# A change to a kernel

A Trainium2 kernel in raw Bass. Each change is traced through the code before it is run; then its result is given, and at the end why.

## The inputs

From the reference program:

~~~python
D_MODEL = 1024
BATCH = 1
SEQ = 256
DEPTH = 2
SSM_HEAD_DIM = 64
SSM_HEADS = D_MODEL // SSM_HEAD_DIM
SSM_WIDTH = SSM_HEADS * SSM_HEAD_DIM
SSM_GROUPS = 2
SSM_STATE = 128
SSM_CONV = 7
SSM_CHUNK = 128
ATTN_HEAD_DIM = 64
ATTN_HEADS = D_MODEL // ATTN_HEAD_DIM
ATTN_KV_HEADS = ATTN_HEADS // 4
ATTN_WIDTH = ATTN_HEADS * ATTN_HEAD_DIM
KV_WIDTH = ATTN_KV_HEADS * ATTN_HEAD_DIM
WINDOW = 128
ATTN_BLOCK = 128
KEY_SPAN = ATTN_BLOCK + 2 * WINDOW
REL_BUCKETS = 32
REL_MAX_DIST = 128
MIX_WIDTH = SSM_WIDTH + ATTN_WIDTH
D_FF = 256 * ((8 * D_MODEL // 3 + 255) // 256)
FFN_CONV = 3
NORM_EPS = 1e-6
BC_WIDTH = SSM_GROUPS * SSM_STATE
CONV_CH = SSM_WIDTH + 2 * BC_WIDTH
Z_END = SSM_WIDTH
XBC_END = Z_END + CONV_CH
DT_END = XBC_END + 2 * SSM_HEADS
Q_END = DT_END + ATTN_WIDTH
K_END = Q_END + KV_WIDTH
IN_COLS = K_END + KV_WIDTH
DEPTH_2 = 4
N_MIXERS = 4
N_CONV_LAYERS = (DEPTH_2 + 3) // 4
N_HGRN_LAYERS = (DEPTH_2 + 2) // 4
N_MLSTM_LAYERS = (DEPTH_2 + 1) // 4
def setup_inputs(seed=0):
    out = dict(first_inputs(seed))
    for name, value in second_inputs(seed + 1).items():
        if name != "x":
            out[name + "_2"] = value
    return out
def setup_inputs(seed=0):
    import zlib
    import numpy as np
    out = dict(_drawn_inputs(seed))
    spreads = {}
    factors = {'conv_b': 3.465,
     'attn_sink': 8.0,
     'ffn_conv_b': 7.838,
     'ffn_conv_b_2': 6.284,
     'cc_b_pw1_2': 8.0,
     'cc_dw_b_2': 7.736,
     'cc_ln_g_2': 5.485,
     'cc_ln_b_2': 8.0,
     'cc_b_pw2_2': 3.581,
     'hg_lb_logits_2': 8.0,
     'hg_norm_g_2': 8.0,
     'ml_conv_b_2': 8.0,
     'ml_w_gates_2': 6.057,
     'ml_norm_g_2': 7.621,
     'ml_skip_2': 8.0}
    for name, (base, spread) in spreads.items():
        noise = np.random.default_rng([zlib.crc32(name.encode()), seed]).standard_normal(out[name].shape)
        drawn = base * np.exp(spread * noise) if base else spread * noise
        out[name] = jnp.asarray(drawn.astype(out[name].dtype))
    for name, factor in factors.items():
        out[name] = (out[name] * factor).astype(out[name].dtype)
    return out
~~~

## The kernel

This version passes the check below. Parts that the changes do not touch are left out, as marked.

~~~python
import itertools
from contextlib import ExitStack
import numpy as np
import concourse.bass as bass
from concourse import mybir
F32 = mybir.dt.float32
I32 = mybir.dt.int32
ALU = mybir.AluOpType
ACT = mybir.ActivationFunctionType
AX = mybir.AxisListType.X
P = 128
T = 256
NT = T // P
D = 1024
KD = D // P
HD = 64
NH = D // HD
GROUPS = 2
# ... lines 19 to 26 left out
SPAN = P + 2 * WINDOW
DFF = 2816
FT = DFF // P
L1, L2 = 2, 4
FFN_TAPS = 3
CC_TAPS = 31
CC_DVE_TILES = 3
# ... lines 34 to 45 left out
ALPHA = (2.0 * L2) ** 0.25
LN_EPS, RMS_EPS = 1e-5, 1e-6
NEG = -1.0e30
BIG = 3.0e38
# ... lines 50 to 69 stand in the diff
    ("ml_conv_w_2", ML_TAPS * IT), ("ml_conv_b_2", IT), ("ml_norm_g_2", IT), ("ml_skip_2", IT),
# ... lines 71 to 77 left out
PAR_BATCHES = -(-PAR_N // P)
EARLY_BATCHES = 2
def row_pieces():
    at = 0
    for name, n in PAR_ROWS:
        r = 0
        while r < n:
            k = min(n - r, P - at % P)
            yield name, r, at, k
# ... lines 87 to 93 stand in the diff
    def __init__(self, sem):
        self.early_rows_in = sem("early_rows_in")
        self.rows_in = sem("rows_in")
        self.x_in = [sem(f"x_in{j}") for j in range(NT)]
        self.small_in = sem("small_in")
# ... lines 99 to 118 left out
        self.cols_act = sem("cols_act")
# ... lines 120 to 124 left out
        self.tail_x = sem("tail_x")
# ... lines 126 to 166 left out
        self.o_read = sem("o_read")
        self.gconv_ready = sem("gconv_ready")
# ... lines 169 to 177 stand in the diff
        self.cu4_in = [sem(f"cu4_in{i}") for i in range(1, KD // 2)]
        self.cv_dve = sem("cv_dve")
# ... lines 180 to 233 left out
def weight_plan(a):
# ... lines 235 to 237 left out
        for src, kt in sources:
# ... lines 239 to 282 left out
    for l in range(L2):
# ... lines 284 to 295 left out
        elif l == 2:
            for c0, name in ((0, "ml_x"), (INNER, "ml_z")):
                for i in range(INNER // UC):
                    job(name, cols(a["ml_w_up_2"][0], c0 + i * UC))
# ... lines 300 to 311 left out
def width(src):
    return min(UC, int(np.prod(src.shape[2:])))
# ... lines 314 to 323 left out
        self.at = {}
    def __call__(self, sem, n=1):
        self.at[sem] = self.at.get(sem, 0) + n
        return self.at[sem]
def build(nc, a, out):
    with ExitStack() as ctx:
        def sb(name, shape, dt=F32):
            return ctx.enter_context(nc.sbuf_tensor("sb_" + name, [P] + shape, dt))
        def sem(name):
# ... lines 333 to 338 stand in the diff
        rel_dram = nc.dram_tensor("rel_scratch", (NH, 2 * T - 1), F32).ap()
# ... lines 340 to 344 left out
        par = sb("par", [PAR_BATCHES * P])
        ident = sb("ident", [P])
# ... lines 347 to 364 left out
        dtb = sb("dtb", [L1])
# ... lines 366 to 372 stand in the diff
        lnp = sb("lnp", [2, 4, KD])
        bmean = sb("bmean", [2 * L2])
# ... lines 375 to 381 left out
        ARENA = 26952
        arena = sb("arena", [ARENA])
        class Place:
            def __init__(self, at=0):
                self.at = at
            def __call__(self, *shape):
                n = int(np.prod(shape))
                v = arena[:, self.at:self.at + n]
                self.at += n
                assert self.at <= ARENA, self.at
# ... lines 392 to 397 left out
        M = [ctx.enter_context(nc.psum_tensor(f"mix_bank{i}", [P, 512], F32)) for i in range(4)]
        s = Signals(sem)
        unit_in = [sem(f"unit_in{i}") for i in range(RING)]
        ada_in = [sem(f"ada_in{i}") for i in range(ADA_RING)]
# ... lines 402 to 410 left out
        scanned_at = ssd.at
# ... lines 412 to 440 left out
        ffn = Place(keep.at)
        fact = ffn(FT, T)
        fraw_at = ffn.at
        fraw = ffn(2, 4, T + FFN_TAPS - 1)
        fcv_at = ffn.at
        fcv = ffn(2, 4, T)
# ... lines 447 to 457 stand in the diff
                return ADA_RING + c % ADA_RING
            if c < ADA_EARLY[layer] or c >= ADA_UNITS - ADA_LATE:
                return 1 + (c + 1) % 2
            return c % ADA_RING
        ada_buffer = [ada_place(layer, c) for layer in range(L2) for c in range(ADA_UNITS)]
        ada_tile = [ada_w[:, b, :, :] if b < ADA_RING else ada_first[:, b - ADA_RING, :, :] for b in ada_buffer]
        ada_before = [max((m for m in range(n) if ada_buffer[m] == b), default=None) for n, b in enumerate(ada_buffer)]
        ada_signal = [b % ADA_RING for b in ada_buffer]
        ada_landed = [16 * ada_signal[:n + 1].count(b) for n, b in enumerate(ada_signal)]
# ... lines 467 to 478 left out
        last_fform = [token_forms(ada_at + 4 * quarter_n * i, kt) for i, kt in enumerate((8, 8, 6))]
# ... lines 480 to 554 left out
        PC = {n: PAR0[n] for n, _ in PAR_ROWS}
# ... lines 556 to 563 left out
        for unit, src, kt in sorted(units, key=lambda u: u[0]):
# ... lines 565 to 593 left out
        for stack, l in fast_stages:
# ... lines 595 to 602 left out
            for made, slots, names in groups:
                seen = [] if slots is not last_slots or made == fast_up(stack, l) else seen
# ... lines 605 to 615 left out
        fast_no = {job[0]: n for n, job in enumerate(fast_jobs)}
        form_no = {unit: n for n, unit in enumerate(fast_units)}
        def form_slot(unit):
            return form_slots[form_no[unit]]
        def form_free(eng, unit):
            before = form_before[form_no[unit]]
            if before is not None:
                eng.wait_ge(s.unit_used, before + 1)
# ... lines 624 to 633 stand in the diff
        def sb_tform_no():
            return tform_no(2, L2 - 1) - 3
# ... lines 636 to 640 left out
        def products(eng, stack, l, i):
            if stack == 1:
                read_out(eng, glu_jobs(1, l)[1][i])
            else:
                eng.wait_ge(s.act_ready, FT // 2 * l + i + 1)
        def spread_pair(eng, i, groups):
            first = max(2 * i, CC_DVE_TILES)
            n = 2 * i + 2 - first
            at = first - CC_DVE_TILES
            for g in groups:
                for r in range(4):
                    eng.dma_start(cc_u4[32 * r:32 * r + 32, at:at + n, g, :],
                                  cc_u[32 * g:32 * g + 32, first:first + n, r:r + CC_U4]).then_inc(s.cu4_in[i - 1], 16)
# ... lines 654 to 705 left out
        def _(pool):
            count = [0]
            def step(ins):
                count[0] += 1
                ins.then_inc(s.pool_step, 1)
                pool.wait_ge(s.pool_step, count[0])
# ... lines 712 to 716 left out
            step(pool.memset(ident[:, :], 1.0))
            select(ident[:, :], [[-1, P]], 0, 1, 0.0)
            pool.affine_select(out=ident[:, :], in_=ident[:, :], compare_op=ALU.is_ge, fill=0.0, base=0,
                               pattern=[[1, P]], channel_multiplier=-1).then_inc(s.const_done, 1)
# ... lines 721 to 728 stand in the diff
                step(pool.memset(pick[32 * g:32 * g + 1, 2, :], 1.0))
            step(pool.tensor_tensor(mask32[:, :], ident[:, 0:32], ident[:, 32:64], ALU.add))
            for g in (2, 3):
                step(pool.tensor_tensor(mask32[:, :], mask32[:, :], ident[:, 32 * g:32 * g + 32], ALU.add))
# ... lines 733 to 742 left out
            step(pool.memset(chunk_keep[:, :].rearrange("p (c t) -> p c t", t=HG_CHUNK)[:, :, 0:1], 0.0))
            select(bwd[:, 0:1], [[0, 1]], -NH, 1, 0.0)
# ... lines 745 to 750 stand in the diff
                    .then_inc(s.small_in, 16)
                pool.dma_start(alog[0:2 * NH, l:l + 1], a["a_log"][l].rearrange("d h -> (d h)").unsqueeze(1))\
                    .then_inc(s.small_in, 16)
                pool.dma_start(sink[:, l, :], a["attn_sink"][l:l + 1, :].to_broadcast([P, NH])).then_inc(s.small_in, 16)
                pool.dma_start(skip_in[:, l, :], a["d_skip"][l:l + 1, :].to_broadcast([P, NH])).then_inc(s.small_in, 16)
            pool.wait_ge(s.const_done, 3)
            pool.wait_ge(s.small_in, 16 * SMALL_LOADS)
# ... lines 758 to 762 left out
            def decay_rows(l, q):
                src = bass.AP(row_dram.tensor, (l * 2 * NH + 4 * q) * T, [[0, P], [NH * T, 2], [1, 4 * T]])
# ... lines 765 to 810 left out
            def tap_loads():
                w = PC["cc_dw_w_2"]
                pool.dma_start(dw_dram[:, 0:CC_TAPS * KD], par[:, w:w + CC_TAPS * KD]).then_inc(s.dw_out, 16)
# ... lines 814 to 816 left out
                for r in range(4):
                    src = bass.AP(dw_dram.tensor, r * KD, [[row, 32], [32 * row, 4], [1, CC_W4]])
                    pool.dma_start(cc_w4[32 * r:32 * r + 32, :, :], src).then_inc(s.dw4_in, 16)
            def tap_weights():
                pool.wait_ge(s.dw4_in, 64)
                for n in range(CC_PE_TILES):
                    m = CC_DVE_TILES + n
                    taps = cc_w4[:, :, m:m + 4 * (CC_ROUNDS - 1) * KD + 1:4 * KD].rearrange("p g j -> p j g")
                    shape = [P, CC_ROUNDS, 4, 32]
# ... lines 826 to 836 stand in the diff
                        pool.wait_ge(s.ho_read, 4)
                    if c == ADA_EARLY[layer]:
                        pool.wait_ge(s.tail_x, 2 * layer + 1)
                        if layer == L2 - 1:
                            gate_loads()
                        if layer == L1 - 1:
                            tap_loads()
                    if c >= 11:
# ... lines 845 to 857 stand in the diff
                for m in range(IT):
# ... lines 859 to 865 left out
            for b in range(2):
                src = bass.AP(ml_dram.tensor, b * 4 * T, [[0, P], [1, 4 * T]])
                pool.dma_start(ml_stab[:, 2 * b:2 * b + 2, :, :].rearrange("p h r t -> p (h r t)"), src)\
                    .then_inc(s.quad_in[b], 16)
            pool.wait_ge(s.tail_x, 11)
            for dst, name in ((fin_g, "post_ln_g_2"), (fin_b, "post_ln_b_2")):
                row = a[name].rearrange("a b c -> (a b) c")[2 * L2 - 1:2 * L2, :]
                pool.dma_start(dst, row.to_broadcast([P, D])).then_inc(s.fin_in, 16)
        @block.tensor
        def _(pe):
            due = Due()
            def parts(job, rhs, ready=None, tokens=False):
# ... lines 878 to 882 left out
                for unit, src, kt in made:
# ... lines 884 to 886 left out
                    for t in range(1 if n < UC else 2):
                        for k in range(kt):
                            if ready and t == 0:
                                ready(k0 + k)
# ... lines 891 to 906 left out
            def run(job, rhs, ready=None, tokens=False):
                fill(parts(job, rhs, ready, tokens))
            def h_tile(k):
# ... lines 910 to 926 stand in the diff
                    pe.wait_ge(bank_read[j % 4], j // 4)
                o = pair(L[j % 4] if bank is None else bank)
# ... lines 929 to 931 left out
                for unit, _, kt in made:
# ... lines 933 to 935 left out
                    order = itertools.product(range(kt), range(2)) if ready else\
                        ((k, t) for t in range(2) for k in range(kt))
                    for k, t in order:
                        if ready and t == 0:
                            ready(k0 + k)
                        mm = pe.matmul(o[:, t, c], w[:, k, t * P:(t + 1) * P], rhs(k0 + k)[:, c],
                                       start=(k0 + k == 0 and t == 0 and (half == 0 or bank is not None)),
# ... lines 943 to 950 left out
            def half_pass(job, rhs, half, ready=None, bank=None, hooks={}):
                for mm in half_steps(job, rhs, half, ready, bank, hooks):
                    pass
                return mm
            def quarter(o, st, mv, first=False):
                n = mv.shape[1]
                for k in range(n):
                    mm = pe.matmul(o, st[:, k, :], mv[:, k, :], start=(first and k == 0), stop=(k == n - 1),
# ... lines 959 to 1058 left out
            def project_tail(jobs_, rhs, norm, ns=1, hook=None):
                tail = jobs_[-ns:]
                for n, job in enumerate(tail):
                    half_pass(job, rhs, 0).then_inc(s.half_done, 1)
                tail_rest(jobs_, rhs, norm, ns, hook)
            def tail_rest(jobs_, rhs, norm, ns=1, hook=None):
                tail = jobs_[-ns:]
                for n, job in enumerate(tail):
                    half_pass(job, rhs, 1, bank=M[2 + n], hooks=join_hooks(norm, jobs_, ns, 0) if n == 0 else {})
                if hook:
                    hook(KD // 2 - 1)
            def heads(jobs_, norm, before, ns, after=None):
                for n, job in enumerate(jobs_[:2]):
                    half_pass(job, h_tile, 0, h_first if n == 0 else None,
                              hooks=join_hooks(norm, before, ns, 1) if n == 0 else {})
                for n, job in enumerate(jobs_[:2]):
                    half_pass(job, h_tile, 1, h_first if n == 0 else None)
                for n, job in enumerate(jobs_[2:]):
                    run(job, h_tile)
                    if after and n:
                        after(n + 2)
            def turn_final(ks, halves):
                for j in halves:
                    for k in ks:
                        bank, first = fin_bank(k, j)
                        mm = pe.transpose(quad(bank)[:, k - first, :], x[:, k, j * P:(j + 1) * P], ident[:, :])
                return mm
            def last_tail(jobs_, rhs):
# ... lines 1087 to 1089 left out
                    read_out(pe, jobs_[3])
                    turn_final((6, 7), (0,)).then_inc(s.fin_turned, 1)
# ... lines 1092 to 1111 stand in the diff
                    if held:
# ... lines 1113 to 1119 stand in the diff
                held, over_h = fast_ups(2, l, before, ns, "mean")
                def over_f(u):
                    return fact[:, 8 * u:min(8 * u + 8, FT), :], last_fform[u], tform_no(2, l, u)
# ... lines 1123 to 1154 left out
                last = l == L2 - 1
# ... lines 1156 to 1160 left out
                def row_of(k):
                    return fact[:, k, :]
                tail = half_steps(d3, row_of, 0)
# ... lines 1164 to 1172 left out
                if last:
                    last_tail(downs, row_of)
                else:
                    tail_rest(downs, row_of, "mean")
            def glu(stack, l, before, ns):
                gates, values, downs = glu_jobs(stack, l)
                if stack == 2 and l >= FAST_FROM:
# ... lines 1180 to 1203 stand in the diff
                    return fact[:, 8 * u:min(8 * u + 8, FT), :], cond_fform[u], tform_no(stack, l, u)
                d0, d1, d2, d3 = downs
                run(d0, row_of, act_first)
                for u in range(3):
                    first_products(d1, u, *over_f(u))
                first_products(d2, 0, *over_f(0))
                for u in range(3):
# ... lines 1211 to 1227 stand in the diff
            pe.wait_ge(s.const_done, 2)
            pe.wait_ge(s.first_w_in, 16)
            pe.transpose(L[1][:, 0:L1 * KD], rows[0:L1 * KD, 0, :], ident[0:L1 * KD, 0:L1 * KD]).then_inc(s.x_turned, 1)
            for j in range(NT):
                pe.wait_ge(s.x_in[j], 16)
                for k in range(KD):
                    mm = pe.transpose(quad(M[k // 2])[:, k % 2 * 2 + j, :], x_tok[:, j, k * P:(k + 1) * P], ident[:, :])
# ... lines 1235 to 1253 left out
            def first_sums():
                pe.wait_ge(s.const_done, 3)
                pe.wait_ge(s.small_in, 16 * SMALL_LOADS)
# ... lines 1257 to 1259 left out
                pe.matmul(M[2][:, 0:2 * L2 * KD], ones[:, :],
# ... lines 1261 to 1638 left out
            def ml_values(i):
# ... lines 1640 to 1649 left out
                for k in range(4):
                    o = pair(M[2 + k // 2])[:, k % 2, :]
                    c0 = (4 * i + k) * P
# ... lines 1653 to 1780 left out
        def _(act):
            due = Due()
            count = [0]
            def step(ins):
                count[0] += 1
                ins.then_inc(s.act_step, 1)
            def settle():
                act.wait_ge(s.act_step, count[0])
# ... lines 1789 to 1793 left out
            def tail_squares(jobs_, ns, half):
                c = slice(half * P, (half + 1) * P)
                if half:
                    act.wait_ge(s.tail_x, due(s.tail_x))
# ... lines 1798 to 1840 left out
            def gate(i):
                act.wait_ge(s.gconv_ready, due(s.gconv_ready))
                act.activation(fcv[:, i % 2, 0:2, :], fcv[:, i % 2, 0:2, :], ACT.Silu).then_inc(s.sg_ready, 1)
# ... lines 1844 to 1954 left out
            step(act.activation(t1[:, 0:4, :].rearrange("p k t -> p (k t)"), x_tok[:, 0, :], ACT.Square,
                                accum_out=ms_tok[:, 0:1]))
            settle()
            act.wait_ge(s.ms_tok, 1)
            act.activation(ms_tok, ms_tok, ACT.Sqrt, scale=1.0 / D, bias=eps[:, 0:1]).then_inc(s.ms_tok, 1)
# ... lines 1960 to 1965 left out
            act.activation(par[:, 0:EARLY_BATCHES * P], L[3][:, 0:EARLY_BATCHES * P], ACT.Copy).then_inc(s.par_cols, 1)
            def later_columns():
                for b in range(4):
# ... lines 1969 to 1971 left out
                    act.activation(par[:, c:c + n], M[b][:, 0:n], ACT.Copy).then_inc(s.par_cols, 1)
            for l in range(L1):
# ... lines 1974 to 1976 left out
                for i, job in enumerate(plan[("xbc", l)]):
# ... lines 1978 to 1980 left out
                    if i:
                        for m in (2 * i - 2, 2 * i - 1):
                            act.wait_ge(s.conv_ready, CT * l + m + 1)
# ... lines 1984 to 1991 stand in the diff
                        step(act.activation(srow[0:32, 1, :], srow[0:32, 1, :], ACT.Exp))
                        settle()
                        act.activation(srow[0:32, 2, :], srow[0:32, 1, :], ACT.Ln, bias=1.0).then_inc(s.lnp_ready, 1)
                for m in (CT - 2, CT - 1):
                    act.wait_ge(s.conv_ready, CT * l + m + 1)
                    act.activation(xbc[:, m, :], xbc[:, m, :], ACT.Silu).then_inc(s.xbc_act, 1)
                if l == 0:
                    act.wait_ge(s.lb_ready, 1)
                    act.activation(lbs, lbs, ACT.Exp).then_inc(s.cols_act, 1)
                def keep_z(i):
                    out_of(plan[("z", l)][i], zs[:, 2 * i:2 * i + 2, :], ACT.Silu)
# ... lines 2003 to 2020 left out
                def keep_q(i):
                    job = plan[("q", l)][i]
                    act.wait_ge(s.unit_used, done_units(job))
                    act.activation(q1[:, 2 * i:2 * i + 2, :], pair(L[job[0] % 4]), ACT.Copy, scale=float(HD) ** -0.5)\
                       .then_inc(bank_read[job[0] % 4], 1)
                def deviations(g):
                    act.wait_ge(s.gstat_ready, GROUPS * l + g + 1)
                    act.activation(std[:, g * T:(g + 1) * T], L[plan[("out1", l)][g][0] % 4][:, T:2 * T], ACT.Sqrt,
                                   scale=float(GROUPS) / D, bias=eps[:, 0:1]).then_inc(s.gstd_ready, 1)
                def softmax(p):
                    b = p % 2
                    act.wait_ge(s.negm_ready, PAIRS * l + p + 1)
                    for e in range(2):
                        for j in range(NT):
                            v = sc[p % 3][:, e, j, :]
                            act.activation(v, v, ACT.Exp, bias=mx[:, 1, b, e, j:j + 1],
                                           accum_out=mx[:, 3, b, e, j:j + 1])
# ... lines 2038 to 2141 left out
            for i, job in enumerate(plan["hg_q"]):
                if i == 2:
                    act.wait_ge(s.b_ready, 2)
                    act.activation(hqs, he, ACT.Exp).then_inc(s.e_ready, 1)
                    act.activation(hks, he, ACT.Exp, scale=-1.0).then_inc(s.e_ready, 1)
# ... lines 2147 to 2160 left out
            for b in range(4):
                act.wait_ge(s.ho_ready, b + 1)
                bank = quad(L[plan["hg_g"][b % 2][0] % 4])
                for q in range(4):
                    step(act.activation(t1[:, 2 * b + q // 2, q % 2 * P:(q % 2 + 1) * P], bank[:, q, :], ACT.Square,
                                        accum_out=hms[:, 4 * b + q:4 * b + q + 1]))
# ... lines 2167 to 2175 left out
            def ml_gate(m):
                act.wait_ge(s.conv_ready, CT * L1 + m + 1)
                act.activation(ml_xc[:, m, :], ml_xc[:, m, :], ACT.Silu).then_inc(s.xbc_act, 1)
# ... lines 2179 to 2315 left out
            def final_squares(ks, j):
# ... lines 2317 to 2319 left out
                act.activation(junk, x_tok[:, j, w], ACT.Square,
                               accum_out=fin_v[:, 3 + ks[0] // 2 - ks[0] // 4, j:j + 1]).then_inc(s.fin_act, 1)
            for turned, ks in ((1, (0, 1, 2, 3)), (2, (4, 5))):
                act.wait_ge(s.fin_turned, turned)
# ... lines 2324 to 2337 left out
        def _(vec):
            due = Due()
            count = [0]
            def step(ins):
                count[0] += 1
                ins.then_inc(s.vec_step, 1)
            def settle():
                vec.wait_ge(s.vec_step, count[0])
            def own(sem, n):
                vec.wait_ge(sem, n)
# ... lines 2348 to 2429 left out
            def gated_tail(jobs_, ns, half, l, which, ms=None):
                c = slice(half * P, (half + 1) * P)
                for n, job in enumerate(jobs_[-ns:]):
# ... lines 2433 to 2436 left out
                    for t in range(2):
# ... lines 2438 to 2442 left out
                        elif t and n == ns - 1:
                            ins.then_inc(s.tail_x, 1)
                        else:
                            step(ins)
            def centre_half(half, v, sum_x, sum_sq):
# ... lines 2448 to 2461 left out
                def scale(k, n):
# ... lines 2463 to 2474 left out
            def post_norm(jobs_, ns, n):
                l, which = n // 2, n % 2
                first = KD // 2 - ns
                for half in range(2):
# ... lines 2479 to 2486 left out
                    else:
                        gated_tail(jobs_, ns, 1, l, which)
                        vec.wait_ge(s.tail_x, due(s.tail_x))
# ... lines 2490 to 2550 left out
            def add_tail(jobs_, ns, half):
                c = slice(half * P, (half + 1) * P)
                for n, job in enumerate(jobs_[-ns:]):
# ... lines 2554 to 2559 left out
                    elif n == ns - 1:
                        ins.then_inc(s.tail_x, 1)
# ... lines 2562 to 2566 left out
            def tap_steps(chains, signals=None):
                taps = len(chains[0][1])
                for j in range(taps):
                    if j:
                        settle()
                    for n, (o, ins_, ws, b) in enumerate(chains):
# ... lines 2573 to 2581 left out
                            step(i)
                    yield
# ... lines 2584 to 2604 stand in the diff
                        ins.then_inc(s.ada_acc, 1)
                ada_n[0] += 1
# ... lines 2607 to 2624 stand in the diff
                settle()
            def pcols(name, at):
                return par[:, PC[name] + at:PC[name] + at + KD]
            def first_columns():
                step(vec.tensor_scalar(lnp[:, 1, 0, :], ada[:, 0, KD:2 * KD], 1.0 / ALPHA, None, ALU.mult))
                step(vec.tensor_copy(lnp[:, 1, 1, :], ada[:, 0, 0:KD]))
                step(vec.tensor_scalar(lnp[:, 1, 2, :], pcols("final_norm_w", 0), ALPHA, None, ALU.mult))
                step(vec.tensor_tensor(lnp[:, 1, 3, :], pcols("cc_b_pw2_2", 0), ada[:, 0, 2 * KD:3 * KD], ALU.mult))
                settle()
            def weight_forms(unit, kt):
# ... lines 2635 to 2640 left out
                own(s.form_first, form_no[unit] + 1)
# ... lines 2642 to 2646 left out
            def row_forms(rows, forms, between=lambda: None):
# ... lines 2648 to 2652 left out
                own(s.tform_ready, due(s.tform_ready, 3) - 1)
# ... lines 2654 to 2708 left out
            def glu(stack, l):
# ... lines 2710 to 2724 left out
                ups = [job for both in zip(gates, values) for job in both]
# ... lines 2726 to 2728 left out
                layer = l if stack == 1 else l + 2
# ... lines 2730 to 2763 left out
                products(vec, stack, l, FT // 2 - 1)
# ... lines 2765 to 2768 left out
                row_forms(fact[:, 16:FT, :], cond_fform[2])
# ... lines 2770 to 2786 left out
                if layer >= 1 and layer < L2 - 1:
                    ada_units(2)
                vec.wait_ge(s.unit_used, done_units(downs[2]))
                if stack == 1:
                    join_plain(downs[2], 2)
# ... lines 2792 to 2798 stand in the diff
                elif stack == 1:
                    first_columns()
# ... lines 2801 to 2807 left out
            def branch_out(name, ns, n, early=(0, 0)):
                norm_columns(n)
                for i, job in enumerate(plan[name][:-ns]):
# ... lines 2811 to 2814 left out
            def fast_glu(l, n):
# ... lines 2816 to 2818 left out
                own(s.pads_ready, due(s.pads_ready))
# ... lines 2820 to 2824 left out
                for i, (g, u) in enumerate(zip(gates, values)):
                    for q, job in ((0, g), (2, u)):
                        if job[0] in fast_no:
                            join_tiles(job, fraw[:, i % 2, q:q + 2, FFN_TAPS - 1:FFN_TAPS - 1 + T])
                        if i < FT // 2 - 1:
# ... lines 2830 to 2856 left out
            vec.tensor_tensor_reduce(out=t1[:, 4:8, :].rearrange("p k t -> p (k t)"), in0=x_tok[:, 1, :],
                                     in1=x_tok[:, 1, :], scale=1.0, scalar=0.0, op0=ALU.mult, op1=ALU.add,
                                     accum_out=ms_tok[:, 1:2]).then_inc(s.ms_tok, 1)
# ... lines 2860 to 2893 left out
            def bounds():
                vec.wait_ge(s.cols_act, 3)
# ... lines 2896 to 2909 left out
            for l in range(L1):
# ... lines 2911 to 2917 left out
                def rates():
                    job = plan[("dt", l)][0]
                    if l == 0:
                        vec.wait_ge(s.small_in, 16 * SMALL_LOADS)
# ... lines 2922 to 2927 left out
                def exponent_rows():
                    if l == 0:
                        vec.wait_ge(s.cols_act, 2)
# ... lines 2931 to 3062 left out
                def logits_of(p):
# ... lines 3064 to 3067 left out
                    for e in range(2):
                        i = p // 4 * 8 + e * 4 + p % 4
                        for j in range(NT):
                            c0 = SPAN - (1 - j) * P - T
# ... lines 3072 to 3444 left out
_INS = """x rel_bias norm1_w w_in conv_w conv_b dt_bias a_log d_skip ssm_norm_w attn_sink
    w_out norm2_w w_up ffn_conv_w ffn_conv_b w_down final_norm_w c_2 ada_w_2 ada_b_2
    post_ln_g_2 post_ln_b_2 ffn_w_up_2 ffn_conv_w_2 ffn_conv_b_2 ffn_w_down_2 cc_w_pw1_2
# ... lines 3448 to 3451 left out
def bucket_onehot():
    rel = np.arange(-(T - 1), T)
    half, exact = BUCKETS // 2, BUCKETS // 4
    n = np.abs(rel)
    nf = np.maximum(n, 1).astype(np.float32)
    far = exact + (np.log(nf / np.float32(exact)) / np.float32(np.log(WINDOW / exact))
                   * np.float32(half - exact)).astype(np.int32)
    bucket = np.where(rel > 0, half, 0) + np.where(n < exact, n, np.minimum(far, half - 1))
    return (np.arange(BUCKETS)[:, None] == bucket[None, :]).astype(np.float32)
def kernel(**inputs):
    import concourse.bacc as bacc
    from concourse.bass_utils import run_bass_kernel_spmd
# ... lines 3464 to 3470 stand in the diff
    build(nc, aps, out)
    r = run_bass_kernel_spmd(nc, [arrays], core_ids=[0])
    return r.results[0]["out"]
~~~

## The check

Each version is built for the chip and then run in the instruction-level simulator with its race detector on. The run must end, and the outputs must be finite and agree with the reference within bounds. A version can fail by a data race, a semaphore race, a deadlock, NaN or inf, wrong values, a read of memory that it has not written, or a refusal by the build. The simulator fills memory that was never written with NaN and refuses most reads of bytes that still belong to an earlier tile.

## Change 1, to the kernel above

~~~diff
--- before.py
+++ after.py
@@ -50,20 +50,18 @@
 UC = 256
 RING = 5
 ADA_RING = 3
-ADA_COLS_AT_ONCE = 4 * UC
 PAIRS = NH // 2
 ADA_COLS = 6 * D // P
 ADA_UNITS = 6 * D // UC
 ADA_EARLY = (8, 8, 7, 8)
 ADA_LATE = 4
-ADA_LAG = 4
 FAST_FROM = 2
 FAST_VALUES = {1: ((1, 2, 3, 4, 5, 6, 7, 8, 9),) * L1, 2: ((1, 3, 5, 7, 9), (2, 4, 6, 8))}
 FORMS = 3
 PAR_ROWS = [
     ("norm1_w", L1 * KD), ("conv_w", L1 * SSM_TAPS * CT), ("conv_b", L1 * CT), ("ssm_norm_w", L1 * KD),
     ("norm2_w", L1 * KD), ("ffn_conv_w", L1 * FFN_TAPS * FT), ("ffn_conv_b", L1 * FT), ("final_norm_w", KD),
-    ("c_2", KD), ("ada_b_2", L2 * ADA_COLS), ("post_ln_g_2", L2 * 2 * KD), ("post_ln_b_2", L2 * 2 * KD),
+    ("ada_b_2", L2 * ADA_COLS), ("post_ln_g_2", L2 * 2 * KD), ("post_ln_b_2", L2 * 2 * KD),
     ("ffn_conv_w_2", L2 * FFN_TAPS * 2 * FT), ("ffn_conv_b_2", L2 * 2 * FT),
     ("cc_b_pw1_2", 2 * KD), ("cc_dw_w_2", CC_TAPS * KD), ("cc_dw_b_2", KD), ("cc_ln_g_2", KD),
     ("cc_ln_b_2", KD), ("cc_b_pw2_2", KD), ("hg_lb_logits_2", L2 * KD), ("hg_norm_g_2", 1),
@@ -87,7 +85,7 @@
             at, r = at + k, r + k
 EARLY_LOADS = sum(at < EARLY_BATCHES * P for _, _, at, _ in row_pieces())
 ROW_LOADS = sum(at >= EARLY_BATCHES * P for _, _, at, _ in row_pieces())
-SMALL_LOADS = 2 + 4 * L1
+SMALL_LOADS = 3 + 4 * L1
 LATE_LOADS = 2 + 3
 GATE_LOADS = 3 * BLK
 class Signals:
@@ -169,9 +167,8 @@
         self.sg_ready = sem("sg_ready")
         self.act_ready = sem("act_ready")
         self.ada_acc = sem("ada_acc")
-        self.ada_summed = sem("ada_summed")
-        self.ada_copied = sem("ada_copied")
-        self.ada_turned = sem("ada_turned")
+        self.c_out = sem("c_out")
+        self.c_in = sem("c_in")
         self.dw_out = sem("dw_out")
         self.dw4_in = sem("dw4_in")
         self.dw4_made = sem("dw4_made")
@@ -333,6 +330,7 @@
             return ctx.enter_context(nc.semaphore(name))
         plan = weight_plan(a)
         jobs = [j for phase in plan.values() for j in phase]
+        c_dram = nc.dram_tensor("c_scratch", (P, KD), F32).ap()
         row_dram = nc.dram_tensor("row_scratch", (L1, 2 * NH, T), F32).ap()
         ml_dram = nc.dram_tensor("gate_scratch", (ML_HEADS, 2 * T), F32).ap()
         dw_dram = nc.dram_tensor("taps_scratch", (P, (CC_TAPS + 1) * KD), F32).ap()
@@ -366,7 +364,6 @@
         alog = sb("alog", [L1])
         rate = sb("rate", [L1])
         relb = sb("relb", [NH])
-        unit_sel = sb("unit_sel", [63])
         c_act = sb("c_act", [KD])
         ada = sb("ada", [L2, ADA_COLS])
         lb = sb("lb", [2, KD])
@@ -447,11 +444,10 @@
         ada_at = ffn.at
         spare_at = ffn.at
         ffn(8 * UC)
-        ffn(ARENA - ffn.at - (ADA_RING * 2 + 2) * ADA_COLS_AT_ONCE - UC)
-        ada_w = ffn(ADA_RING, 2, ADA_COLS_AT_ONCE)
-        ada_part = ffn(2, ADA_COLS_AT_ONCE)
-        ada_rows = ffn(UC)
-        first_at = scanned_at - ADA_RING * 2 * ADA_COLS_AT_ONCE
+        ffn(ARENA - ffn.at - ADA_RING * 2 * D - 2 * D - UC)
+        ada_w = ffn(ADA_RING, 2, D)
+        c_row = ffn(D)
+        first_at = scanned_at - ADA_RING * 2 * D
         ada_first = arena[:, first_at:scanned_at].rearrange("p (b k c) -> p b k c", b=ADA_RING, k=2)
         def ada_place(layer, c):
             if layer < L1 and c < ADA_EARLY[layer]:
@@ -624,10 +620,6 @@
         def ada_beside(layer, p):
             beside = ADA_UNITS - ADA_EARLY[layer] - ADA_LATE
             return p * beside // FT
-        def ada_ready(layer, count):
-            if count <= ADA_EARLY[layer]:
-                return -1
-            return next((p for p in range(FT - ADA_LAG) if ADA_EARLY[layer] + ada_beside(layer, p + 1) >= count), None)
         def tform_no(stack, l, u=None):
             mixers = (0, 0, 2, 3)[l] if stack == 2 else 0
             return 3 * (4 * fast_stages.index((stack, l)) + (0 if u is None else u + 1) + mixers)
@@ -721,8 +713,6 @@
             for t, v in ((from_s, 1.0), (hg_mask, 1.0), (blk_mask, 1.0), (mask4, 0.0),
                          (neg_below, 0.0), (chunk_keep, 1.0), (ones_row, 1.0), (zero_row, 0.0), (bwd, 1.0)):
                 step(pool.memset(t[:], v))
-            step(pool.memset(unit_sel[:, :], 0.0))
-            step(pool.memset(unit_sel[:, 31:32], 1.0))
             step(pool.memset(pick[:, :, :], 0.0))
             for g in range(4):
                 step(pool.memset(pick[32 * g:32 * g + 1, g // 2, :], 1.0))
@@ -745,6 +735,7 @@
             step(pool.tensor_scalar(bwd[:, 1:2], bwd[:, 0:1], -2.0, 1.0, ALU.mult, ALU.add))
             pool.memset(eps[:, 1:2], LN_EPS).then_inc(s.const_done, 1)
             pool.dma_start(relb[0:BUCKETS, :], a["rel_bias"]).then_inc(s.small_in, 16)
+            pool.dma_start(c_act[:, :], a["c_2"].rearrange("o (p k) -> (o p) k", p=P)).then_inc(s.small_in, 16)
             pool.dma_start(onehot[0:BUCKETS, 0:2 * T - 1], a["bucket_onehot"]).then_inc(s.small_in, 16)
             for l in range(L1):
                 pool.dma_start(dtb[0:2 * NH, l:l + 1], a["dt_bias"][l].rearrange("d h -> (d h)").unsqueeze(1))\
@@ -826,11 +817,16 @@
                     pool.tensor_tensor(cc_st[:, n, :, :, :], mask32[:, :].unsqueeze(1).unsqueeze(1).to_broadcast(shape),
                                        taps.unsqueeze(3).to_broadcast(shape), ALU.mult).then_inc(s.dw4_made, 1)
                     yield
+            pool.wait_ge(s.cols_act, 1)
+            pool.dma_start(c_dram, c_act[:, :]).then_inc(s.c_out, 16)
+            pool.wait_ge(s.c_out, 16)
             n = 0
             for layer in range(L2):
                 if layer < L1:
                     ssd_rows(layer)
                     pool.wait_ge(s.unit_used, plan[("out1", layer)][0][1][0][0] + 1)
+                if layer < L1:
+                    pool.dma_start(c_row, bass.AP(c_dram.tensor, 0, [[0, P], [1, D]])).then_inc(s.c_in, 16)
                 beside = tap_weights() if layer == L1 - 1 else gate_weights() if layer == L2 - 1 else iter(())
                 for c in range(ADA_UNITS):
                     if layer == L2 - 1 and c == 6:
@@ -845,13 +841,11 @@
                         next(beside, None)
                     if ada_before[n] is not None:
                         pool.wait_ge(s.ada_acc, ada_before[n] + 1)
-                    src = a["ada_w_2"][layer][c % 4 * 2 * P:(c % 4 + 1) * 2 * P,
-                                              c // 4 * ADA_COLS_AT_ONCE:(c // 4 + 1) * ADA_COLS_AT_ONCE]\
-                        .rearrange("(k p) c -> p k c", p=P)
+                    src = a["ada_w_2"][layer][c * UC:(c + 1) * UC, :].rearrange("(t p) k -> p t k", p=P)
                     pool.dma_start(ada_tile[n], src).then_inc(ada_in[ada_signal[n]], 16)
                     n += 1
             pool.wait_ge(s.tail_x, 8)
-            pool.wait_ge(s.ada_turned, 4)
+            pool.wait_ge(s.ada_acc, L2 * ADA_UNITS)
             pool.wait_ge(s.late_in, 16 * LATE_LOADS)
             for i in range(3):
                 dst = ml_bd[:, i, :, :].rearrange("p m (g o) -> p m g o", o=BLK)
@@ -910,17 +904,6 @@
                 return h[:, k, :]
             def h_first(k):
                 pe.wait_ge(s.h_ready, due(s.h_ready))
-            ada_n = [0]
-            def ada_quad():
-                first = ada_n[0]
-                r = first % ADA_UNITS // 4
-                pe.wait_ge(s.ada_acc, first + 4)
-                for j in range(4):
-                    mm = pe.matmul(M[3][32 * j:32 * j + 32, 0:UC], unit_sel[:, 31 - r:63 - r],
-                                   ada_part[:, first // 4 % 2, j * UC:(j + 1) * UC], start=(r == 0),
-                                   stop=(r == ADA_UNITS // 4 - 1))
-                mm.then_inc(s.ada_summed, 1)
-                ada_n[0] += 4
             def half_steps(job, rhs, half, ready=None, bank=None, hooks={}):
                 j, made = job
                 if half == 0 and j >= 4:
@@ -1092,20 +1075,18 @@
                 half_pass(jobs_[3], rhs, 1, bank=M[2], hooks={8: first_tail})
                 pe.wait_ge(s.tail_x, 2 * L1 + 2 * L2)
                 turn_final((6, 7), (1,)).then_inc(s.fin_turned, 1)
-            def fast_ups(stack, l, before, ns, norm, after=lambda n: None):
+            def fast_ups(stack, l, before, ns, norm):
                 gates, values, _ = glu_jobs(stack, l)
                 ups = [job for both in zip(gates, values) for job in both]
                 heads(ups[:2], norm, before, ns)
-                after(1)
                 over_h = (h[:, :, :], hform, tform_no(stack, l))
                 held = None
-                for n, job in enumerate(ups[2:]):
+                for job in ups[2:]:
                     if job[0] in fast_no:
                         first_products(job, 0, *over_h)
                         if held:
                             last_products(held, 0, *over_h)
                         held = job
-                        after(n + 2)
                         continue
                     stream = parts(job, h_tile)
                     fill(stream, KD)
@@ -1113,7 +1094,6 @@
                         last_products(held, 0, *over_h)
                         held = None
                     fill(stream)
-                    after(n + 2)
                 return held, over_h
             def fast_glu(l, before, ns):
                 downs = glu_jobs(2, l)[2]
@@ -1180,24 +1160,10 @@
                     fast_glu(l, before, ns)
                     return
                 kind = "square" if stack == 1 else "mean"
-                layer = l if stack == 1 else l + 2
-                ready = [ada_ready(layer, 4 * (r + 1)) for r in range(ADA_UNITS // 4)]
-                def condition(n):
-                    if n == 1:
-                        pe.wait_ge(s.tail_x, 2 * layer + 1)
-                    for p in ready:
-                        if p is not None and n == (1 if p < 0 else p + ADA_LAG):
-                            ada_quad()
-                fast_ups(stack, l, before, ns, kind, condition)
+                fast_ups(stack, l, before, ns, kind)
                 def act_first(k):
                     if k % 2 == 0:
                         products(pe, stack, l, k // 2)
-                def conditioning(i):
-                    pe.wait_ge(s.ada_copied, ada_n[0] // ADA_UNITS)
-                    for t in range(2):
-                        c0 = UC + t * P
-                        mm = pe.transpose(M[3][:, c0:c0 + P], ada_rows[:, t * P:(t + 1) * P], ident[:, :])
-                    mm.then_inc(s.ada_turned, 1)
                 def row_of(k):
                     return fact[:, k, :]
                 def over_f(u):
@@ -1211,17 +1177,14 @@
                     last_products(d1, u, *over_f(u))
                 first_products(d2, 1, *over_f(1))
                 first_products(d2, 2, *over_f(2))
-                if ready.count(None) > 1:
-                    ada_quad()
                 tail = half_steps(d3, row_of, 0)
                 fill(tail, 2 * KD)
                 for u in range(3):
                     last_products(d2, u, *over_f(u))
-                ada_quad()
                 for mm in tail:
                     pass
                 mm.then_inc(s.half_done, 1)
-                tail_rest(downs, row_of, kind, 1, conditioning)
+                tail_rest(downs, row_of, kind)
             def turn_rows(b, bank, at):
                 n = min(P, PAR_N - b * P)
                 return pe.transpose(bank[:, at * P:at * P + n], rows[0:n, b, :], ident[0:n, 0:n])
@@ -1984,8 +1947,8 @@
                             act.activation(xbc[:, m, :], xbc[:, m, :], ACT.Silu).then_inc(s.xbc_act, 1)
                     if l == 0 and i == 4:
                         act.wait_ge(s.par_cols, 5)
-                        act.activation(c_act[:, :], par[:, PC["c_2"]:PC["c_2"] + KD], ACT.Silu).then_inc(s.cols_act, 1)
                         act.wait_ge(s.small_in, 16 * SMALL_LOADS)
+                        act.activation(c_act[:, :], c_act[:, :], ACT.Silu).then_inc(s.cols_act, 1)
                         act.activation(rate[0:2 * NH, :], alog[0:2 * NH, :], ACT.Exp).then_inc(s.cols_act, 1)
                     if i == 4:
                         act.wait_ge(s.nu_ready, l + 1)
@@ -2584,21 +2547,13 @@
             ada_n = [0]
             def ada_unit():
                 n = ada_n[0]
+                layer, c = divmod(n, ADA_UNITS)
+                vec.wait_ge(s.c_in, 16 * min(layer + 1, L1))
                 vec.wait_ge(ada_in[ada_signal[n]], ada_landed[n])
-                if n % 4 == 0 and n >= 8:
-                    vec.wait_ge(s.ada_summed, n // 4 - 1)
-                o = ada_part[:, n // 4 % 2, :]
                 for k in range(2):
-                    w = ada_tile[n][:, k, :]
-                    col = c_act[:, n % 4 * 2 + k:n % 4 * 2 + k + 1]
-                    if n % 4 == 0 and k == 0:
-                        ins = vec.tensor_scalar(o, w, col, None, ALU.mult)
-                    else:
-                        if k:
-                            settle()
-                        else:
-                            own(s.ada_acc, n)
-                        ins = vec.scalar_tensor_tensor(out=o, in0=w, scalar=col, in1=o, op0=ALU.mult, op1=ALU.add)
+                    w, col = ada_tile[n][:, k, :], 2 * c + k
+                    ins = vec.tensor_tensor_reduce(out=w, in0=w, in1=c_row, scale=1.0, scalar=0.0, op0=ALU.mult,
+                                                   op1=ALU.add, accum_out=ada[:, layer, col:col + 1])
                     if k == 0:
                         step(ins)
                     else:
@@ -2607,18 +2562,11 @@
             def ada_units(count):
                 for _ in range(count):
                     ada_unit()
-            def ada_copy():
-                vec.wait_ge(s.ada_summed, ada_n[0] // ADA_UNITS * (ADA_UNITS // 4))
-                vec.tensor_copy(ada_rows[:, :], M[3][:, 0:UC]).then_inc(s.ada_copied, 1)
             def ada_finish(l):
-                vec.wait_ge(s.ada_turned, ada_n[0] // ADA_UNITS)
+                own(s.ada_acc, ada_n[0])
+                settle()
                 b = PC["ada_b_2"] + l * ADA_COLS
-                for t in range(2):
-                    turned = M[3][:, UC + t * P:UC + (t + 1) * P].rearrange("p (j r) -> p r j", j=4)
-                    step(vec.tensor_tensor(ada[:, l, :].rearrange("p (r j t) -> p t r j", j=4, t=2)[:, t, :, :],
-                                           turned[:, 0:ADA_UNITS // 4, :],
-                                           par[:, b:b + ADA_COLS].rearrange("p (r j t) -> p t r j", j=4, t=2)[:, t, :, :],
-                                           ALU.add))
+                step(vec.tensor_tensor(ada[:, l, :], ada[:, l, :], par[:, b:b + ADA_COLS], ALU.add))
                 settle()
                 for c in (KD, 4 * KD):
                     step(vec.tensor_scalar(ada[:, l, c:c + 2 * KD], ada[:, l, c:c + 2 * KD], 1.0, None, ALU.add))
@@ -2792,7 +2740,6 @@
                 else:
                     join_to_x(downs[2], 2, l)
                     gather(downs[2], 2)
-                ada_copy()
                 if stack == 1 and l == 0:
                     rms_tail(downs, 1, pcols("norm1_w", KD), h, s.h_ready)
                     due(s.h_ready, 2 * KD)
@@ -3464,7 +3411,8 @@
     nc = bacc.Bacc("TRN2", target_bir_lowering=False, num_devices=1)
     arrays, aps = {}, {}
     for name in _INS + ["bucket_onehot"]:
-        v = np.ascontiguousarray(bucket_onehot() if name == "bucket_onehot" else inputs[name])
+        v = bucket_onehot() if name == "bucket_onehot" else np.asarray(inputs[name])
+        v = np.ascontiguousarray(v.transpose(0, 2, 1) if name == "ada_w_2" else v)
         arrays[f"in_{name}"] = v
         aps[name] = nc.dram_tensor(f"in_{name}", v.shape, mybir.dt.from_np(v.dtype), kind="ExternalInput").ap()
     out = nc.dram_tensor("out", (1, T, D), F32, kind="ExternalOutput").ap()
~~~

### Trace

1. The hunks, in order.
   - Constants: `ADA_COLS_AT_ONCE` and `ADA_LAG` go, `c_2` leaves `PAR_ROWS`, and `SMALL_LOADS` becomes 3 + 4*L1.
   - Semaphores: `ada_summed`, `ada_copied` and `ada_turned` go; `c_out` and `c_in` come.
   - Memory: `c_dram` is new, `unit_sel` goes, and `ada_part` and `ada_rows` give way to `c_row`.
   - Pool: the `unit_sel` memsets go. It loads `c_act`, stores it to `c_dram`, broadcasts it into `c_row` for layers 0 and 1, uses a new `ada_w_2` source pattern, and ends on `ada_acc`.
   - PE: `ada_quad`, `condition`, `conditioning` and the transposes in `M[3]` go.
   - ACT: Silu of `c_act` runs in place.
   - Vector: `ada_unit` becomes two `tensor_tensor_reduce`; `ada_copy` goes; `ada_finish` adds the bias in place.
   - Host: `ada_w_2` is transposed.

2. Arena layout. Before, the filler left (3*2+2)*1024 + 256 = 8448 elements at the end. Now it leaves 3*2*1024 + 2*1024 + 256 = 8448.
   - `ada_w` therefore starts at 26952 - 8448 = 18504 in both versions and ends at 24648.
   - `c_row` takes 24648 to 25672, exactly the old `ada_part[:, 0, :]`, and the assert holds.
   - `first_at = scanned_at - 6144` is unchanged. The buffers keep their places.

3. Parameter rows. The rows ahead of `c_2` number 16+168+24+16+16+132+44+8 = 424 (with `CT` 12), so both early batches (256 rows) are unchanged.
   - Every later row moves down by 8. `row_pieces`, `ROW_LOADS` and `PC` derive from the list, so the counts follow.
   - The only printed use of `PC["c_2"]` is removed. `par_cols` reaches 5 from one early and four later copies regardless. No stale index shows.

4. Small loads. Is the sum right? Pool issues `relb`, `c_act`, `onehot`, then 4 per layer for two layers: 3 + 8 = 11, and the total is 176. Waits use `16 * SMALL_LOADS`, the full total, so partial completions cannot satisfy them.

5. `c_act`. DMA writes it, ACT waits `small_in` 176 before the Silu (that wait now stands above it), and increments `cols_act` to 1. `rate` makes 2, `lbs` makes 3; the vector waits at 2 and 3 keep their meaning.
   - Pool waits `cols_act` 1, stores to `c_dram`, and waits `c_out` 16 before any read. The Trainium skill's DMA page says that a dependent DMA needs the first one's completion semaphore; this wait supplies it.
   - Could Pool's new wait close a cycle? ACT reaches that Silu after `par_cols` 5 and `small_in`, and Pool issued the small loads earlier and already waited for them. The work delayed is `ssd_rows(0)`. Printed lines show ACT needing nothing from that work before i == 4 of `xbc`. No cycle is seen.

6. Order of the values. `c_act[p, k]` holds c[8p + k], and `c_dram` of shape (128, 8) stores it at 8p + k, so the flat order is c itself. `bass.AP(..., [[0, P], [1, D]])` puts c[0..1023] in every partition.
   - The host gives `ada_w_2` as (4, 6144, 1024). Unit c takes rows 256c to 256c+255 as `(t p) k -> p t k`, so tile[p, t, :] is the weight column 256c + 128t + p.
   - The dot product goes to `ada[:, layer, 2c + t]`. First trip: c=0 gives columns 0 and 1. Middle: c=12 gives 24 and 25. Last: c=23 gives 46 and 47 of 48.
   - The bias row q in `par` covers outputs 128q to 128q+127, which is the same layout, so a straight add matches. The values agree.

7. Vector instruction. `out=w, in0=w, in1=c_row` are [128, 1024] fp32 in SBUF, all starting at partition 0. The exact overlap is elementwise in place, with two sources, and the skill says a `tensor_tensor` has no 2-port mode. The form already appears in the kernel for `ms_tok`. Legal.
   - k=0 steps `vec_step`; k=1 increments `ada_acc`. The removed `settle()` served an accumulation into a shared `o`; the two reductions now touch different rows and different columns.
   - Pool reuses a tile after `ada_before[n] + 1`, the count that the k=1 instruction makes. Does this cover the k=0 write? The vector queue is strict FIFO, and the k=1 instruction starts behind it with the same shape. The skill does warn that a same-engine reader can see a preceding write stale, but this consumer is a DMA behind a later instruction's completion.

8. `ada_finish`. It reads columns that both kinds of instruction wrote. `own(s.ada_acc, ada_n[0])` covers the k=1 writes (24, 50, 74, 96) and `settle()` covers the k=0 ones. The later scaling has its own settle. Closed.

9. `c_in`. Layer 0 waits 16, layer 1 waits 32, and layers 2 and 3 wait min(3, 2)*16 = 32. Pool issues exactly two broadcasts.
   - Could the second DMA overwrite `c_row` while layer 0 still reads, or blur the wait for 16? Pool first waits `unit_used` of layer 1's `out1`. That unit follows the whole first GLU, in which the last layer 0 units run and whose result the vector engine forms. The order holds transitively.

10. Does `c_row` survive into layers 2 and 3 without a reload? `ada_place` gives early and late units there buffers 1 and 2 of `ada_w`, from 20552 to 24648, and Pool fills some of them for layer 2 without waiting for the mixer. So stack 2's first mixer must stay clear of that band.
    - Just above it, the old `ada_part[:, 0]` was written by the early units of each layer. That shows the band free at those moments, not between them. The mixer Places are left out, and no printed line writes over 24648 to 25672 between layers 1 and 3.
    - For stack 1 the region is reloaded after `out1` has begun, the same gate as `ada_first`. Whether an SSM buffer above is still read then also lies in lines left out.

11. Removed waits. PE's `tail_x` wait in `condition` protected `ada_quad`'s writes to `M[3]`, which are gone, as are `ada_copy` and the transposes behind `ada_turned`. `tail_rest` accepts a missing hook through `if hook`, and `fast_ups` is called with matching arguments.
    - Pool's final wait becomes `ada_acc` 96 = 4*24. It proves that every tile and `c_row` have been consumed before `ml_bd` is built. It is reachable, since 96 units are run.

12. Weighing. Values, counts, shapes, space and semaphore totals all close on printed lines. The riskiest new access is the `c_row` read in layers 2 and 3, ordered by `vec.wait_ge(s.c_in, 16 * min(layer + 1, L1))`; its contents rest on a band of the arena that no printed line rewrites. The forecast is that the version passes, with a remaining chance of wrong values or a race from a mixer buffer there.

Verdict before the run: it passes the check (chance of passing: 80 in 100).

### Result

The version passed the check.

## Why change 1 passed

A near version was refused by the build:

~~~text
ValueError: Your last dimension for c_scratch ap.ap=[[1, 128], [128, 8]] isn't contiguous! This results in O(n) DMAs for 1 element each. Fix or silence with `dma_start(..., allow_slow_non_contiguous=True)` or `with nc.allow_non_contiguous_dma(reason=...)`, which add [1, 1] padding
  line 3418, in kernel: build(nc, aps, out)
  line 697, in build: @block.gpsimd
  line 820, in _: pool.dma_start(c_dram.rearrange("k p -> p k"), c_act[:, :]).then_inc(s.c_out, 16)
~~~

From that version to this one (the hunks that bear on the fault; one other is left out):

~~~diff
--- before.py
+++ after.py
@@ -86,5 +86,5 @@
 EARLY_LOADS = sum(at < EARLY_BATCHES * P for _, _, at, _ in row_pieces())
 ROW_LOADS = sum(at >= EARLY_BATCHES * P for _, _, at, _ in row_pieces())
-SMALL_LOADS = 2 + 4 * L1
+SMALL_LOADS = 3 + 4 * L1
 LATE_LOADS = 2 + 3
 GATE_LOADS = 3 * BLK
@@ -331,5 +331,5 @@
         plan = weight_plan(a)
         jobs = [j for phase in plan.values() for j in phase]
-        c_dram = nc.dram_tensor("c_scratch", (KD, P), F32).ap()
+        c_dram = nc.dram_tensor("c_scratch", (P, KD), F32).ap()
         row_dram = nc.dram_tensor("row_scratch", (L1, 2 * NH, T), F32).ap()
         ml_dram = nc.dram_tensor("gate_scratch", (ML_HEADS, 2 * T), F32).ap()
@@ -736,4 +736,5 @@
             pool.memset(eps[:, 1:2], LN_EPS).then_inc(s.const_done, 1)
             pool.dma_start(relb[0:BUCKETS, :], a["rel_bias"]).then_inc(s.small_in, 16)
+            pool.dma_start(c_act[:, :], a["c_2"].rearrange("o (p k) -> (o p) k", p=P)).then_inc(s.small_in, 16)
             pool.dma_start(onehot[0:BUCKETS, 0:2 * T - 1], a["bucket_onehot"]).then_inc(s.small_in, 16)
             for l in range(L1):
@@ -818,5 +819,5 @@
                     yield
             pool.wait_ge(s.cols_act, 1)
-            pool.dma_start(c_dram.rearrange("k p -> p k"), c_act[:, :]).then_inc(s.c_out, 16)
+            pool.dma_start(c_dram, c_act[:, :]).then_inc(s.c_out, 16)
             pool.wait_ge(s.c_out, 16)
             n = 0
@@ -1947,6 +1948,6 @@
                     if l == 0 and i == 4:
                         act.wait_ge(s.par_cols, 5)
-                        act.activation(c_act[:, :], par[:, PC["c_2"]:PC["c_2"] + KD], ACT.Silu).then_inc(s.cols_act, 1)
                         act.wait_ge(s.small_in, 16 * SMALL_LOADS)
+                        act.activation(c_act[:, :], c_act[:, :], ACT.Silu).then_inc(s.cols_act, 1)
                         act.activation(rate[0:2 * NH, :], alog[0:2 * NH, :], ACT.Exp).then_inc(s.cols_act, 1)
                     if i == 4:
~~~

The place most easily broken is the path of `c_2` through `c_dram` into `c_row`. The dot product needs c in flat order in each partition.

In the near version `c_act` came from `par`, so `c_act[p, k]` held c[128k + p]. Flat order then required `c_dram.rearrange("k p -> p k")`. Its last dimension has step 128, and the message refuses exactly that `ap=[[1, 128], [128, 8]]`. The rule comes from the message: the last dimension must be contiguous unless the slow form is allowed. The Trainium skill's DMA page gives the cost: one descriptor per element, here 1024.

This version loads `a["c_2"].rearrange("o (p k) -> (o p) k", p=P)`, so `c_act[p, k]` holds c[8p + k]. With `c_scratch` shaped `(P, KD)`, the plain store `pool.dma_start(c_dram, c_act[:, :])` has eight contiguous elements per partition and lands at 8p + k. The flat broadcast is therefore still c.

Silu is elementwise, so the new layout does not affect it. Its input now arrives by DMA. `act.wait_ge(s.small_in, 16 * SMALL_LOADS)` stands above it and counts 11 loads, 176. `cols_act` 1 and `c_out` 16 order the store and the broadcast.

The trace in hindsight. Steps 4 to 6 decided it: the 176 count, the wait above the Silu, and flat order 8p + k through `c_dram`. Step 6 checked the order of the values but never asked whether the store's last dimension is contiguous, the rule that refused the near version; the reasons are thus incomplete there. Steps 5, 9 and 10 rested partly on left-out lines: what else waits on `ssd_rows`, where the layer 0 units run, and the mixer buffers near 24648 to 25672. The pass settles those doubts for the simulator. A run on the chip: not run.

To carry over. When a change routes a column-laid vector through a DRAM scratch to obtain a row, check both the flat order and that each DMA side's last dimension is contiguous; loading it as `(p k)` meets both.
